# A change to a kernel

A Trainium2 kernel in raw Bass. Each change is traced through the code before it is run; then its result is given, and at the end why.

## The inputs

From the reference program:

~~~python
D_MODEL = 1024
BATCH = 1
SEQ = 512
DEPTH = 1
CHUNK = 64
Q_BLOCK = 128
EPS = 1e-6
POOL_WIDTH = D_MODEL // 4
POOL_WINDOWS = (2, 4, 8, 16)
POOL_GROUPS = len(POOL_WINDOWS)
POOL_GROUP = POOL_WIDTH // POOL_GROUPS
GLA_WIDTH = D_MODEL // 4
GLA_HEADS = 4
GLA_HEAD_DIM = GLA_WIDTH // GLA_HEADS
GLA_GATE_RANK = 16
GLA_TAU = 16.0
FOX_WIDTH = D_MODEL - POOL_WIDTH - GLA_WIDTH
FOX_HEAD_DIM = 64
FOX_HEADS = FOX_WIDTH // FOX_HEAD_DIM
D_FF = ((-(-8 * D_MODEL // 3)) + 255) // 256 * 256
IN_SIZES = (POOL_WIDTH,
            GLA_WIDTH, GLA_WIDTH, GLA_WIDTH, GLA_WIDTH,
            GLA_GATE_RANK,
            FOX_WIDTH, FOX_WIDTH, FOX_WIDTH,
            FOX_HEADS)
IN_WIDTH = sum(IN_SIZES)
MLA_HEADS = 8
MLA_NOPE = 64
MLA_ROPE = 32
MLA_V = 64
MLA_Q_RANK = 384
MLA_KV_RANK = 256
ROPE_BASE = 10000.0
MLA_WIDTH = MLA_HEADS * MLA_V
DSA_HEADS = 8
DSA_HEAD_DIM = 64
DSA_WIDTH = DSA_HEADS * DSA_HEAD_DIM
IDX_HEADS = 8
IDX_DIM = 32
TOPK_MAX = 256
REL_BUCKETS = 32
def setup_inputs(seed=0):
    out = dict(first_inputs(seed))
    for name, value in second_inputs(seed + 1).items():
        if name != "x":
            out[name + "_2"] = value
    return out
def setup_inputs(seed=0):
    import zlib
    import numpy as np
    out = dict(_drawn_inputs(seed))
    spreads = {}
    factors = {'ln1': 3.177,
     'b_a': 3.667,
     'gla_gn': 7.651,
     'ln2': 3.874,
     'norm_g_2': 4.293,
     'g_q_lat_2': 8.0,
     'g_kv_lat_2': 8.0}
    for name, (base, spread) in spreads.items():
        noise = np.random.default_rng([zlib.crc32(name.encode()), seed]).standard_normal(out[name].shape)
        drawn = base * np.exp(spread * noise) if base else spread * noise
        out[name] = __import__('jax').numpy.asarray(drawn.astype(out[name].dtype))
    for name, factor in factors.items():
        out[name] = (out[name] * factor).astype(out[name].dtype)
    return out
~~~

## The kernel

This version passes the check below. Parts that the changes do not touch are left out, as marked.

~~~python
from contextlib import ExitStack
import numpy as np
import concourse.bass as bass
from concourse import mybir
from concourse.alu_op_type import AluOpType as ALU
F32 = mybir.dt.float32
F32R = mybir.dt.float32r
BF16 = mybir.dt.bfloat16
ACT = mybir.ActivationFunctionType
AX = mybir.AxisListType.X
D = 1024
T = 512
NK = D // 128
# ... lines 14 to 20 left out
REL = 640
# ... lines 22 to 24 left out
O_FQ, O_FK, O_FV, O_FF = 1296, 1808, 2320, 2832
P_QL, P_CKV, P_KR, P_ZA = 0, 384, 640, 672
P_QB, P_KB, P_VB, P_ZB = 1184, 1696, 2208, 2720
P_QI, P_KI, P_WI, P_GA, P_GB = 3232, 3488, 3520, 3528, 4552
# ... lines 29 to 37 left out
    def __init__(self, sem, by=1):
        self.sem, self.by, self.n, self.total, self.value = sem, by, 0, 0, {}
    def tick(self, *names):
        self.n += self.by
        for name in names:
            self.value[name] = self.n
        return self.sem, self.by
# ... lines 45 to 48 left out
class Queue:
    def __init__(self, e, counting=False):
        self.e, self.counting, self.passed = e, counting, {}
    def wait_ge(self, *points):
        if self.counting:
            return
        need = {}
        for point in points:
            if point is None:
                continue
            signal, name = point
            value = signal.total if name is None else signal.value[name]
            if value > max(self.passed.get(id(signal), 0), need.get(id(signal), (0, 0))[1]):
                need[id(signal)] = signal, value
        for key, (signal, value) in need.items():
            self.passed[key] = value
            self.e.wait_ge(signal.sem, value)
# ... lines 66 to 71 left out
class Ring:
    def __init__(self, bufs):
        self.bufs, self.free, self.n = bufs, [None] * len(bufs), 0
    def ready(self, count=1):
        return all(self.free[(self.n + i) % len(self.bufs)] != "taken" for i in range(count))
    def take(self):
        i = self.n % len(self.bufs)
        self.n += 1
        free = self.free[i]
        assert free != "taken", "a buffer is taken before it was released"
        self.free[i] = "taken"
        return i, self.bufs[i], free
    def give(self, i, point):
        self.free[i] = point
def weave(main, side, per):
    due = 0.0
    live = True
    rates = per if isinstance(per, list) else [per]
    for n, _ in enumerate(main):
        due += rates[min(n, len(rates) - 1)]
        while live and due >= 1:
            due -= 1
            got = next(side, "end")
            live = got != "end"
            if got == "not yet":
                due = 0.0
    for _ in side:
        pass
def run(gen):
    for _ in gen:
        pass
def chain(*gens):
    for g in gens:
        yield from g
def cols(c0, n=128):
    return tuple(range(c0, c0 + n))
def f32(ap):
    return ap.bitcast(F32)
# ... lines 110 to 114 left out
def build(nc, wall, xT, vecs, wa, wp, relb, cf, cph, coh, cb, scratch, outT):
    plan = []
    ctx = ExitStack()
    with ctx:
        KB = 1024
        place = {"at": 16896}
        def at(name, shape, dt, off):
            return nc.alloc_sbuf_tensor_at(name, shape, dt, offset=off)
        def fixed(name, shape, dt=F32):
            size = int(np.prod(shape[1:])) * (2 if dt == BF16 else 4)
            t = at(name, shape, dt, place["at"])
            place["at"] += (size + 31) // 32 * 32
            return t
        X = fixed("X", [128, NK, T])
        HH = fixed("HH", [128, NK, T], F32R)
        HL = fixed("HL", [128, NK, T], F32R)
        WS = fixed("WS", [128, NST, UT * 128])
# ... lines 132 to 138 stand in the diff
        eps = fixed("eps", [128, 1])
        Rb = fixed("Rb", [128, T])
        Rf_at = place["at"]
# ... lines 142 to 144 left out
        acc1_at = place["at"]
# ... lines 146 to 158 left out
        def sub(name, shape, dt, off):
            return at(name, shape, dt, R + int(off * KB))
# ... lines 161 to 167 left out
        g_kh = sub("g_kh", [128, T], F32, 74)
        g_kt = sub("g_kt", [128, 4, 128], F32, 28)
        g_q = sub("g_q", [128, 2, T], F32, 32)
# ... lines 171 to 185 stand in the diff
        icnt = sub("icnt", [128, 2, T], F32, 84)
        rset = sub("rset", [128, T], F32, 88)
# ... lines 188 to 227 left out
        def signal(name, by=1):
            signals.append(Signal(ctx.enter_context(nc.semaphore(name)), by))
            return signals[-1]
# ... lines 231 to 237 stand in the diff
        w_hi, w_low_v, w_low_g = signal("w_hi"), signal("w_low_v"), signal("w_low_g")
        fill = signal("fill")
        hi, low = signal("hi"), signal("low")
        square, total_v, total_g = signal("square"), signal("total_v"), signal("total_g")
        dense, sums = signal("dense"), signal("sums")
        norm_a, norm_v = signal("norm_a"), signal("norm_v")
# ... lines 244 to 249 stand in the diff
        row_max, neg_max, exps, moved = signal("row_max"), signal("neg_max"), signal("exps"), signal("moved")
        inverse, share = signal("inverse"), signal("share")
        gated_v = signal("gated_v")
        gate_up, merge = signal("gate_up"), signal("merge")
        idx_p, idx_a, idx_v, topk = signal("idx_p"), signal("idx_a"), signal("idx_v"), signal("topk")
        rope, row_p, row_a = signal("rope"), signal("row_p"), signal("row_a")
        last_a, last_v, last_g = signal("last_a"), signal("last_v"), signal("last_g")
# ... lines 257 to 259 left out
        known = set()
# ... lines 261 to 263 left out
        now = {"low": w_low_v, "due": 0.0, "per": 0.0, "product": None}
# ... lines 265 to 267 left out
        def do(kind, **kw):
            steps.append((kind, kw))
# ... lines 270 to 290 left out
        def product(name, mat, k0, column, x, n, out, x0=0, ring=None):
            ring = ring or d_ring
            i, b, free = ring.take()
            part = []
            for k in range(n):
                while (x, x0 + k) not in known:
                    yield "not yet"
                part.append((tile((mat, k0 + k, column)), k))
                if k % 2 == 1 or k == n - 1:
                    do("mm", name=name, tiles=part, n=n, x=x, x0=x0, b=b, free=free)
                    part = []
                    if k < n - 1:
                        go_behind()
                        yield
            now["product"] = name
            ring.give(i, out(b))
            yield
# ... lines 308 to 329 left out
        def scaled(name, dst, k, rows=slice(0, 128), norm=None, free=None):
            def out(b):
                do("scaled", name=name, dst=dst, k=float(k), b=b, norm=norm, free=free)
                known.add(name)
                return out_v(name)
            return out
# ... lines 336 to 373 left out
        for (name, _, dst), b in zip(firsts, early):
            scaled(name, dst, 1.0, norm=norm_a("n1"))(b)
        d_ring.free = [out_v("sm"), out_v("pu0")]
        y_ring.free = [out_v("pu1"), out_v("gk0")]
        fr = slice(32, 40)
        i, t1, free1 = tmp_ring.take()
        j, t2, free2 = sq_ring.take()
# ... lines 381 to 391 left out
        def gla_pair(hp):
            i, t3, free3 = tmp_ring.take()
            do("gla_ref", hp=hp, t3=t3, free=free3)
            yield
            do("gla_qi", hp=hp, t3=t3)
            yield
            do("gla_ki", hp=hp, t3=t3)
            tmp_ring.give(i, gla_a(("ki", hp)))
            yield
            i, t4, free4 = tmp_ring.take()
            do("gla_qe", hp=hp, t4=t4, free=free4)
            yield
            do("gla_kh", hp=hp, t4=t4)
            tmp_ring.give(i, gla_v(("kh", hp)))
            yield
            yield
            i, b, free = t_ring.take()
            do("gla_turn", hp=hp, b=b, free=free)
            t_ring.give(i, gla_a(("kt", hp)))
            yield
            for hl in range(2):
                i, b, free = s_ring.take()
                do("gla_att", hp=hp, hl=hl, b=b, free=free)
                s_ring.give(i, gla_v(("att", hp, hl)))
                yield
            i0, b0, free0 = s_ring.take()
            i1, b1, free1 = s_ring.take()
            do("gla_kv", hp=hp, b=[b0, b1], free=[free0, free1])
            s_ring.give(i0, gla_v(("S", hp)))
            s_ring.give(i1, gla_v(("S", hp)))
            yield
            yield
            i, b, free = y_ring.take()
            j, sq, free_sq = sq_ring.take()
            n, b2, free_b2 = t_ring.take()
            m, t5, free_t5 = tmp_ring.take()
            do("gla_y", hp=hp, b=b, free=free, sq=sq, free_sq=free_sq, b2=b2, free_b2=free_b2, t5=t5, free_t5=free_t5)
            y_ring.give(i, gla_v(("gn", hp)))
            t_ring.give(n, gla_a(("ln", hp)))
            sq_ring.give(j, gla_p(("sum", hp)))
            tmp_ring.give(m, gla_v(("y", hp)))
            known.add(("gla", hp))
            yield
        def gla_out():
            for hp in range(2):
                do("gla_out", hp=hp)
                known.add(("mix", 2 + hp))
            yield
        n1 = norm_a("n1")
# ... lines 441 to 450 left out
        def gate_products():
            for j in range(2):
                yield from product(f"gg{j}", "w_in", 0, cols(O_GG + 128 * j), "h1", NK,
                                   scaled(f"gg{j}", g_g[:, j, :], 0.5, norm=n1))
                swish(f"gg{j}", g_g[:, j, :])
        def pool_out():
            for j in range(2):
                i, b, free = t_ring.take()
                m, t1, free1 = tmp_ring.take()
                do("pool_out", j=j, b=b, free=free, t1=t1, free1=free1)
                t_ring.give(i, pool_a(j))
                tmp_ring.give(m, low(("mix", j)))
                known.add(("mix", j))
                yield
        st_ring = Ring([small[:, 4 * i:4 * i + 4] for i in range(8)])
        def attention(pairs, p_ring, pt_ring):
# ... lines 467 to 472 left out
            def step_b():
# ... lines 474 to 477 left out
                _, pt, free_pt = s["pair"]["pt"]
# ... lines 479 to 483 left out
            def step_c():
                s = to_c.pop(0)
                i, b, free = y_ring.take()
                pt_i, pt, _ = s["pair"]["pt"]
# ... lines 488 to 490 left out
            def step_d():
# ... lines 492 to 495 left out
                else:
                    j, t1, free1 = tmp_ring.take()
# ... lines 498 to 502 left out
            for ready, begin in pairs:
# ... lines 504 to 506 left out
                for hl in range(2):
                    for i in range(4):
# ... lines 509 to 513 left out
                        st_i, st, free_st = st_ring.take()
# ... lines 515 to 528 left out
            while to_share or to_b or to_c or to_d:
# ... lines 530 to 534 left out
                if to_c:
                    step_c()
                    yield
# ... lines 538 to 554 stand in the diff
                   scale=rtok[:, tb:tb + 1], norm=norm_a("n1t"), free=pool_g("end"))
# ... lines 556 to 566 stand in the diff
        gen = gla_products()
        for _ in range(4):
# ... lines 569 to 577 stand in the diff
            def out(b):
                do("add_x", name=name, m=m, b=b)
                return out_v(name)
            return out
        def halve_next(kind, m, free):
            do("halve_next", what=kind, m=m, free=free)
            known.add((kind, m))
        def wo_rest(m):
            def out(b):
                do("add_x", name=("wo", m, 1), m=m, b=b)
                add_square(("n2", m), total_v, X[:, m, :], None, out_v(("wo", m, 1)))
# ... lines 589 to 618 stand in the diff
            t_ring.give(i, norm_a("n2 ln"))
        def gate_out(half, j):
            jj = half * FH + j
# ... lines 622 to 640 left out
        for half in range(2):
            for j in range(FH):
                jj = half * FH + j
                gen = product(("gate", jj), "w_gu", 0, cols(jj * 128), "h2", NK, gate_out(half, j))
# ... lines 645 to 657 left out
        def norm3():
            ready = [total_g(("n3", 7)), total_g(("n3f", 7))]
# ... lines 660 to 663 left out
            m, t1, free1 = tmp_ring.take()
# ... lines 665 to 671 left out
        e_ring.free = d_ring.free + y_ring.free
# ... lines 673 to 681 left out
        gen = product("qi0", "w_in_2", 0, cols(P_QI), "h3", NK,
# ... lines 683 to 690 left out
        d_ring.free, y_ring.free = e_ring.free[0:2], e_ring.free[2:4]
# ... lines 692 to 698 left out
        m1, t1, free1 = tmp_ring.take()
        m2, t2, free2 = tmp_ring.take()
# ... lines 701 to 809 left out
        for _ in range(6):
            next(side)
        i, b, free = t_ring.take()
# ... lines 813 to 831 left out
        def dsa_products(p):
            while not b_ring.ready():
                yield "not yet"
            i, qk, free = b_ring.take()
# ... lines 836 to 841 left out
        def dsa_pair(p):
            i_qk, qk = dsa_in[p]
            z_i, z = gates[f"zb{p}"]
            def begun(hl, i, u):
# ... lines 846 to 884 left out
        for _ in range(3):
            next(side)
        weave(attention([(lambda p=p: p in mla_in and f"za{p}" in gates, lambda p=p: mla_pair(p)) for p in range(4)]
                        + [(lambda p=p: p in dsa_in and f"zb{p}" in gates and dsa_ready(), lambda p=p: dsa_pair(p))
                           for p in range(4)],
                        pc_ring, pt_ring), side, [0.9] * 66 + [0.85])
# ... lines 891 to 914 left out
        i, b, free = t_ring.take()
# ... lines 916 to 925 left out
        def sync_program(q):
            e = q.e
            def load(u):
                if u < NU:
                    if u >= NST:
                        q.wait_ge(split_low(u - NST))
                    e.dma_start(WS[:, u % NST, :], wall[u]).then_inc(*w_in[u % NST].tick(u))
            for kind, s in steps:
                if kind == "start":
                    e.dma_start(V[:, :], vecs).then_inc(*vecs_in.tick())
                    for c in range(NK):
                        e.dma_start(X[:, c, :], xT[:, c, :]).then_inc(*x_in[c].tick())
# ... lines 938 to 944 stand in the diff
                    e.dma_start(wa_sb[:, :], wa).then_inc(*consts_in.tick())
                    e.dma_start(wp_sb[:, :, :], wp).then_inc(*consts_in.tick())
                    e.dma_start(icnt[:, :, :], cph[:, 0:1024].rearrange("p (a n) -> p a n", a=2)).then_inc(
                        *consts_in.tick())
                    e.dma_start(rset[:, :], cph[:, 1024:1536]).then_inc(*consts_in.tick())
                elif kind == "split":
# ... lines 951 to 965 stand in the diff
                        e.dma_start(i_k[32 * g:32 * g + 32, :], i_s[0:32, :]).then_inc(*keys_in.tick())
                elif kind == "row_out":
                    q.wait_ge(row_a(1))
                    e.dma_start(scratch[:, 0, :], brow[:, :]).then_inc(*row_out.tick())
                elif kind == "copy_rows":
                    for hd in s["heads"]:
                        src = scratch[hd:hd + 1, 0, :]
                        src = bass.AP(tensor=src.tensor, offset=src.offset, ap=[[0, 127], [1, REL]])
                        q.wait_ge(row_out())
                        e.dma_start(scratch[hd, 1:128, :], src).then_inc(*copies_out[hd].tick())
                elif kind == "bias_in":
                    hd = s["hd"]
                    src = scratch[hd:hd + 1, 0, :]
                    src = bass.AP(tensor=src.tensor, offset=src.offset + 127, ap=[[REL - 1, 128], [1, T]])
# ... lines 980 to 990 left out
        def tensor_program(q):
# ... lines 992 to 997 left out
            for kind, s in steps:
# ... lines 999 to 1073 left out
                elif kind == "gla_y":
# ... lines 1075 to 1086 left out
                    m.then_inc(*gla_p.tick(("y", hp)))
                    q.wait_ge(gla_a(("square", hp)), s["free_b2"])
                    e.matmul(s["b2"][:, :], gones[:, :], s["sq"][:, :], start=True, stop=True).then_inc(
                        *gla_p.tick(("sum", hp)))
                elif kind == "pool_out":
                    j = s["j"]
                    q.wait_ge(pool_g("end"), s["free"], consts_in())
                    e.matmul(s["b"][:, :], wp_sb[:, j, :], p_d[:, j, :], start=True, stop=True).then_inc(
                        *pool_p.tick(j))
                elif kind in ("logits_fox", "logits_mla", "logits_dsa"):
                    b, i, hl, u = s["b"], s["i"], s["hl"], s["u"]
# ... lines 1098 to 1108 stand in the diff
                        e.matmul(b[:, 0:n], s["qk"][0][:, qs], s["qk"][1][:, 0:n], start=True, stop=False)
                        m = e.matmul(b[:, qs], identb[:, 0, :], identb[:, 2, :], start=False, stop=True)
                    else:
                        q.wait_ge(out_v(f"kb{hd // 2}"), s["free"])
                        e.matmul(b[:, 0:n], s["qk"][r, 0, qs], s["qk"][r, 1, 0:n], start=True, stop=False)
                        if i == 0:
                            m = e.matmul(b[:, qs], identb[:, 0, :], identb[:, 2, :], start=False, stop=True)
# ... lines 1116 to 1119 left out
                    m.then_inc(*logits.tick(u))
# ... lines 1121 to 1160 left out
        def scalar_program(q):
            e = q.e
            for kind, s in steps:
# ... lines 1164 to 1192 left out
                elif kind == "out_tok":
                    q.wait_ge(dense((s["name"], s["tb"])), s["norm"], s["free"])
                    n = 512 if s["name"] == "av" else 256
                    e.activation(s["dst"], s["b"][:, 0:n], ACT.Copy, scale=s["scale"]).then_inc(
                        *out_a.tick((s["name"], s["tb"])))
                elif kind == "forget":
                    bf = V[fr, VEC["b_f"][0]:VEC["b_f"][0] + 1]
                    q.wait_ge(out_v("sm"), s["free1"], vecs_in())
                    e.activation(s["w1"], smz[fr, :], ACT.Abs, bias=bf).then_inc(*forget_a.tick("abs"))
                    q.wait_ge(forget_a("abs"))
# ... lines 1203 to 1208 stand in the diff
                    e.activation(t1[:, :], s["b"][:, :], ACT.Abs, bias=vec("b_a", hp)).then_inc(*gla_a.tick(("abs", hp)))
                    q.wait_ge(gla_a(("abs", hp)))
                    e.activation(t1[:, :], t1[:, :], ACT.Exp, scale=-1.0).then_inc(*gla_a.tick(("gexp", hp)))
# ... lines 1212 to 1229 left out
                elif kind == "gla_turn":
                    q.wait_ge(gla_p(("kt", s["hp"])))
                    e.activation(g_kt[:, :, :].rearrange("p a n -> p (a n)"), s["b"][:, :], ACT.Copy).then_inc(
                        *gla_a.tick(("kt", s["hp"])))
                elif kind == "gla_y":
                    hp = s["hp"]
                    q.wait_ge(gla_p(("y", hp)), s["free_sq"])
                    e.activation(s["sq"][:, :], s["b"][:, :], ACT.Square).then_inc(*gla_a.tick(("square", hp)))
                    q.wait_ge(gla_p(("sum", hp)), s["free_t5"])
                    e.activation(s["t5"][:, :], s["b2"][:, :], ACT.Ln, scale=1.0 / 64, bias=eps[:, :]).then_inc(
                        *gla_a.tick(("ln", hp)))
                    q.wait_ge(gla_a(("ln", hp)))
# ... lines 1242 to 1255 stand in the diff
                    src = s["p"] if kind == "logits_dsa" else s["b"]
                    q.wait_ge(neg_max(u), s["free_p"])
                    e.activation(s["p"][:, 0:n], src[:, 0:n], ACT.Exp, bias=st[:, 0:1], scale=1.0,
                                 accum_out=st[:, 1:2]).then_inc(*exps.tick(u))
                elif kind == "turn":
                    i, hl, pt = s["i"], s["hl"], s["pt"]
                    if hl == 0:
                        dst = strided(pt, turned_at(0, 0) + 128 * i, 640, i + 1)
                    else:
                        dst = strided(pt, turned_at(1, i) + 128 * i, 768, i + 1)
                    q.wait_ge(turned(s["u"]), s["free_pt"], pool_g("end"), gla_v(("bc", 1)))
                    e.activation(dst, s["b"][:, 0:128 * i + 128].rearrange("p (a n) -> p a n", n=128),
                                 ACT.Copy).then_inc(*moved.tick(s["u"]))
# ... lines 1269 to 1275 stand in the diff
                        e.activation(YAH[:, p, :], t1[:, :], ACT.Copy).then_inc(*hi.tick(("ya", p)))
                    else:
                        q.wait_ge(gated_v(s["u"]))
                        e.activation(YBH[:, p, :], t1[:, :], ACT.Copy).then_inc(*hi.tick(("yb", p)))
                elif kind == "halve_next":
                    m = s["m"]
                    scale = vec("ln2", m) if s["what"] == "h2" else rtok[:, 8 + m:9 + m]
                    x_name = ("wo", m, 1) if s["what"] == "h2" else ("down", m, 1)
                    q.wait_ge(out_v(x_name), s["free"], None if s["what"] == "h2" else norm_v("gain"))
                    e.activation(HH[:, m, :], X[:, m, :], ACT.Copy, scale=scale).then_inc(*hi.tick((s["what"], m)))
# ... lines 1286 to 1378 left out
        def vector_program(q):
            e = q.e
            for kind, s in steps:
# ... lines 1382 to 1402 left out
                    e.scalar_tensor_tensor(s["dst"], s["b"][:, :], s["k"], Rb[:, :], ALU.mult, ALU.mult).then_inc(
                        *out_v.tick(s["name"]))
# ... lines 1405 to 1408 left out
                elif kind == "forget":
                    bf = V[fr, VEC["b_f"][0]:VEC["b_f"][0] + 1]
                    w1, w2 = s["w1"], s["w2"]
                    q.wait_ge(out_v("sm"), s["free2"])
                    e.tensor_scalar(w2, smz[fr, :], bf, 0.0, ALU.add, ALU.min).then_inc(*forget_v.tick("min"))
                    q.wait_ge(forget_v("min"), forget_a("ln"))
                    e.tensor_tensor(w2, w2, w1, ALU.subtract).then_inc(*forget_v.tick("log"))
                    q.wait_ge(forget_v("log"), fill("w1"))
                    e.tensor_tensor_scan(F[fr, :], w1, w2, 0.0, ALU.mult, ALU.add).then_inc(*forget_v.tick("sum"))
# ... lines 1418 to 1429 stand in the diff
                    e.tensor_scalar(t2[:, :], s["b"][:, :], vec("b_a", hp), 0.0, ALU.add, ALU.min).then_inc(
                        *gla_v.tick(("min", hp)))
                    q.wait_ge(gla_v(("min", hp)), gla_a(("gln", hp)))
                    e.tensor_tensor(t2[:, :], t2[:, :], t1[:, :], ALU.subtract).then_inc(*gla_v.tick(("log", hp)))
                    q.wait_ge(gla_v(("log", hp)), consts_in())
# ... lines 1435 to 1465 left out
                elif kind == "gla_att":
                    hp, hl = s["hp"], s["hl"]
                    q.wait_ge(gla_p(("att", hp, hl)), fill("g_at"))
                    for par in range(2):
                        o = slice(64 * par, 64 * par + 64)
                        src = s["b"][o, 0:256].rearrange("p (n c) -> p n c", c=64)
                        dst = g_at[o, hl, :, 64 * par:64 * par + 64]
# ... lines 1473 to 1477 left out
                elif kind == "gla_kv":
                    hp = s["hp"]
                    for n in range(7):
                        for hl in range(2):
                            r = slice(64 * hl, 64 * hl + 64)
                            cs = slice(64 * hl, 64 * hl + 64)
                            src = s["b"][n % 2][r, (n // 2) * 128 + 64 * hl:(n // 2) * 128 + 64 * hl + 64]
# ... lines 1485 to 1496 left out
                elif kind == "gla_out":
# ... lines 1498 to 1501 left out
                    q.wait_ge(hi(("mix", 2 + hp)))
                    e.tensor_tensor(ML[:, 2 + hp, :], o, f32(MH[:, 2 + hp, :]), ALU.subtract).then_inc(
# ... lines 1504 to 1510 stand in the diff
                    n, st, u = 128 * (s["i"] + 1), s["st"], s["u"]
                    q.wait_ge(logits(u), s["free_st"])
                    e.tensor_reduce(st[:, 0:1], s["b"][:, 0:n], AX, ALU.max, negate=True).then_inc(*neg_max.tick(u))
                elif kind == "logits_dsa":
                    n, st, u = 128 * (s["i"] + 1), s["st"], s["u"]
                    q.wait_ge(logits(u), bias_in[u[1] % 2](u[1]), s["free_p"], s["free_st"])
                    e.tensor_tensor_reduce(out=s["p"][:, 0:n], in0=s["b"][:, 0:n], in1=s["bias"][u[1]][1][:, 512 - n:512],
                                           scale=1.0, scalar=GONE, op0=ALU.add, op1=ALU.max,
                                           accum_out=st[:, 3:4]).then_inc(*row_max.tick(u))
                    q.wait_ge(row_max(u))
                    e.tensor_scalar(st[:, 0:1], st[:, 3:4], -1.0, None, ALU.mult).then_inc(*neg_max.tick(u))
                elif kind == "share":
                    st, u, n = s["st"], s["u"], 128 * (s["i"] + 1)
# ... lines 1524 to 1573 left out
                elif kind == "norm3":
# ... lines 1575 to 1578 left out
                    q.wait_ge(norm_a("n3 ln2"))
                    e.tensor_tensor(Rb[:, :], Rb[:, :], s["t1"][:, :], ALU.add).then_inc(*norm_v.tick("n3 log"))
                    q.wait_ge(norm_a("n3t ln2"))
# ... lines 1582 to 1588 stand in the diff
                    for n in range(8):
                        r = slice(64, 96) if n < 4 else slice(96, 128)
                        e.tensor_tensor(a_k[n % 4][r, :], t1[64:96, :], t2[64:96, :], ALU.add).then_inc(
                            *rope.tick("end" if n == 7 else ("key", n)))
# ... lines 1593 to 1635 left out
                    e.tensor_tensor(s["dst"][0:64, :], s["b"][r, :], RK[r, :], ALU.mult).then_inc(*out_v.tick(s["name"]))
                elif kind == "mla_q":
                    q.wait_ge(dense(s["name"]), norm_v("lq"), s["free"])
                    e.scalar_tensor_tensor(s["dst"][:, :], s["b"][:, :], 96.0 ** -0.5, RQ[:, :], ALU.mult,
                                           ALU.mult).then_inc(*out_v.tick(s["name"]))
# ... lines 1641 to 1661 left out
        def gpsimd_program(q):
            e = q.e
            before = [None]
            def tick(signal, *names):
                before[0] = signal(names[0])
                return signal.tick(*names)
            for kind, s in steps:
                if kind == "start":
                    q.wait_ge(before[0])
                    e.memset(ones[:, :], 1.0).then_inc(*tick(fill, "ones"))
                    q.wait_ge(before[0])
                    e.memset(eps[:, :], EPS).then_inc(*tick(fill, "eps"))
                elif kind == "split":
                    u = s["u"]
                    if unit_low[u] is w_low_g:
                        q.wait_ge(before[0], w_hi(u))
                        e.tensor_tensor(WL[:, u % NW, :], WS[:, u % NST, :], f32(WH[:, u % NW, :]),
                                        ALU.subtract).then_inc(*tick(w_low_g, u))
                elif kind == "forget":
# ... lines 1681 to 1693 stand in the diff
                        e.memset(b[:, :, 0:16], 0.0).then_inc(*tick(pool_g, ("zero", n)))
                    src, w = p_u, 1
                    span = slice(16, 16 + T)
                    for step in range(4):
                        dst = p_a[step % 2]
                        q.wait_ge(before[0], out_v("pu1"), pool_g(("sub", step - 1)) if step else pool_g(("zero", 2)))
                        e.tensor_tensor(dst[:, :, span], src[:, :, span], src[:, :, 16 - w:16 - w + T],
                                        ALU.add).then_inc(*tick(pool_g, ("sum", step)))
                        w *= 2
                        j, r = step // 2, slice(64 * (step % 2), 64 * (step % 2) + 64)
                        q.wait_ge(before[0], pool_g(("sum", step)), consts_in())
# ... lines 1705 to 1709 left out
                        src = dst
# ... lines 1711 to 1738 left out
        def _(eng):
            sync_program(Queue(eng))
        @block.scalar
        def _(eng):
            scalar_program(Queue(eng))
        @block.vector
        def _(eng):
            vector_program(Queue(eng))
        @block.gpsimd
        def _(eng):
            gpsimd_program(Queue(eng))
        @block.tensor
        def _(eng):
# ... lines 1752 to 1770 left out
def constants():
    p = np.arange(128)
    cf = np.zeros((128, 896), np.float32)
# ... lines 1774 to 1795 left out
def kernel(**inputs):
# ... lines 1797 to 1801 left out
    def give(name, shape, dt):
        ap = nc.dram_tensor(name, shape, dt, kind="ExternalInput").ap()
        order.append(name)
        return ap
# ... lines 1806 to 1812 left out
    cf = give("cf", (128, 896), F32)
# ... lines 1814 to 1816 left out
    scratch = nc.dram_tensor("scratch", (8, 128, REL), F32, kind="Internal").ap()
# ... lines 1818 to 1831 left out
    for name, (at, n) in VEC.items():
# ... lines 1833 to 1849 left out
~~~

## The check

Each version is built for the chip and then run in the instruction-level simulator with its race detector on. The run must end, and the outputs must be finite and agree with the reference within bounds. A version can fail by a data race, a semaphore race, a deadlock, NaN or inf, wrong values, a read of memory that it has not written, or a refusal by the build. The simulator fills memory that was never written with NaN and refuses most reads of bytes that still belong to an earlier tile.

## Change 1, to the kernel above

~~~diff
--- before.py
+++ after.py
@@ -132,7 +132,9 @@
         WH = fixed("WH", [128, NW, UT * 128], F32R)
         WL = fixed("WL", [128, NW, UT * 128], F32R)
         ident = fixed("ident", [128, 128])
+        RT_at = place["at"]
         RT = fixed("RT", [128, T])
+        f_rows = at("f_rows", [24, T], F32, RT_at)
         identb = fixed("identb", [128, 3, 128], BF16)
         ones = fixed("ones", [128, 128])
         V = fixed("V", [128, NVEC])
@@ -171,15 +173,20 @@
         g_k = sub("g_k", [128, 2, T], F32, 36)
         g_g = sub("g_g", [128, 2, T], F32, 40)
         g_v = sub("g_v", [128, 4, 256], F32, 44)
-        f_qk = [sub(f"f_qk{i}", [128, 2, T], F32, 48 + 4 * i) for i in range(2)]
+        f_st = [sub(f"f_st{i}", [128, 2, T], F32, o) for i, o in enumerate((84, 88, 32, 40))]
         f_v = sub("f_v", [128, 4, T], F32, 56)
-        f_lq = sub("f_lq", [128, 2, T], BF16, 64)
-        f_lk = sub("f_lk", [128, 2, T], BF16, 66)
+        f_s1 = [[sub(f"f_s1{i}{hl}", [128, T], F32R, o) for hl, o in enumerate(os)] for i, os in
+                enumerate(((36, 38), (44, 46)))]
+        f_m1 = [[sub(f"f_m1{i}{hl}", [128, T], F32R, o) for hl, o in enumerate(os)] for i, os in
+                enumerate(((76, 78), (80, 82)))]
+        f_s2 = [[sub(f"f_s2{i}{hl}", [128, T], F32R, o) for hl, o in enumerate(os)] for i, os in
+                enumerate(((48, 52), (64, 72)))]
+        f_m2 = [[sub(f"f_m2{i}{hl}", [128, T], F32R, o) for hl, o in enumerate(os)] for i, os in
+                enumerate(((50, 54), (66, 74)))]
         p_d = sub("p_d", [128, 2, T], F32, 68)
         Pb = [sub(f"Pb{i}", [128, T], F32, 68 + 2 * i) for i in range(2)]
         F = sub("F", [128, T], F32, 72)
-        parts = [sub(f"part{j}", [128, T], BF16, 16 + j) for j in range(3)]
-        negs = [sub(f"neg{j}", [128, T], BF16, 19 + j) for j in range(3)]
+        parts = [sub(f"part{j}", [128, T], F32R, 16 + 2 * j) for j in range(3)]
         PT = sub("PT", [128, 2560], F32, 84)
         g_S = sub("g_S", [128, 8, 128], F32, 76)
         g_at = sub("g_at", [128, 2, 4, 128], F32, 80)
@@ -231,7 +238,8 @@
         x_in = [signal(f"x_in{c}", 16) for c in range(NK)]
         w_in = [signal(f"w_in{k}", 16) for k in range(NST)]
         vecs_in, consts_in, rel_in = signal("vecs_in", 16), signal("consts_in", 16), signal("rel_in", 16)
-        forget_in, keys_in, row_out = signal("forget_in", 16), signal("keys_in", 16), signal("row_out", 16)
+        rows_in, forget_in = signal("rows_in", 16), [signal(f"forget_in{i}", 16) for i in range(2)]
+        rope_in, keys_in, row_out = signal("rope_in", 16), signal("keys_in", 16), signal("row_out", 16)
         copies_out = [signal(f"copies_out{h}", 16) for h in range(8)]
         bias_in = [signal(f"bias_in{i}", 16) for i in range(2)]
         y_out = signal("y_out", 16)
@@ -244,6 +252,7 @@
         out_v, out_a = signal("out_v"), signal("out_a")
         tanh, silu = signal("tanh"), signal("silu")
         forget_a, forget_v = signal("forget_a"), signal("forget_v")
+        stack_a, stack_v = signal("stack_a"), signal("stack_v")
         gla_p, gla_a, gla_v = signal("gla_p"), signal("gla_a"), signal("gla_v")
         pool_p, pool_a, pool_g = signal("pool_p"), signal("pool_a"), signal("pool_g")
         logits, turned, mixed = signal("logits"), signal("turned"), signal("mixed")
@@ -538,17 +547,19 @@
                 if to_b:
                     step_b()
                     yield
-        fq_ring = Ring(f_qk)
+        stack_ring = Ring([0, 1])
         fox_in = {}
         def fox_products(p):
-            while not fq_ring.ready():
+            yield from product(f"fq{p}", "w_in", 0, cols(O_FQ + 128 * p), "h1", NK,
+                               scaled(f"fq{p}", f_st[p][:, 0, :], 0.125, norm=n1, free=[pool_g("end")]))
+            yield from product(f"fk{p}", "w_in", 0, cols(O_FK + 128 * p), "h1", NK,
+                               scaled(f"fk{p}", f_st[p][:, 1, :], 1.0, norm=n1, free=[pool_g("end")]))
+        def fox_stack(p):
+            while not stack_ring.ready():
                 yield "not yet"
-            i, qk, free = fq_ring.take()
-            yield from product(f"fq{p}", "w_in", 0, cols(O_FQ + 128 * p), "h1", NK,
-                               scaled(f"fq{p}", qk[:, 0, :], 0.125, norm=n1, free=[free, pool_g("end")]))
-            yield from product(f"fk{p}", "w_in", 0, cols(O_FK + 128 * p), "h1", NK,
-                               scaled(f"fk{p}", qk[:, 1, :], 1.0, norm=n1, free=[free, pool_g("end")]))
-            fox_in[p] = i, qk
+            i, _, free = stack_ring.take()
+            do("stack_fox", p=p, i=i, free=free)
+            fox_in[p] = i
         def fox_v(c2):
             def out(b, tb):
                 do("out_tok", name=f"fv{c2}", tb=tb, dst=f_v[:, tb, c2 * 256:c2 * 256 + 256], b=b,
@@ -556,11 +567,11 @@
                 return out_a((f"fv{c2}", tb))
             yield from product_tok(f"fv{c2}", "w_in", cols(O_FV + 256 * c2, 256), "h1", out)
         def fox_pair(p):
-            i_qk, qk = fox_in[p]
+            i_st = fox_in[p]
             def begun(hl, i, u):
                 if hl == 1 and i == 3:
-                    fq_ring.give(i_qk, logits(u))
-            return {"a": "fox", "p_no": p, "qk": [qk, qk], "begun": begun, "to": "mix", "to_n": 4 + p, "z": None,
+                    stack_ring.give(i_st, logits(u))
+            return {"a": "fox", "p_no": p, "qk": [i_st, i_st], "begun": begun, "to": "mix", "to_n": 4 + p, "z": None,
                     "z_ring": None}
         gla_front(0)
         do("pool_means")
@@ -569,9 +580,11 @@
             next(gen)
         gla_front(1)
         run(gen)
-        run(fox_v(0))
-        run(pool_out())
-        run(fox_products(0))
+        now["low"] = w_low_g
+        do("stack_fill")
+        weave(chain(fox_v(0), pool_out(), fox_products(0), fox_products(1)), chain(gla_pair(0), gla_pair(1)), 1.0)
+        do("stack_fill_late")
+        run(fox_stack(0))
         p_ring, pt_ring = Ring(Pb + [Rf]), Ring([PT])
         hold_h1 = ("wo", 7, 0)
         def add_x(name, m):
@@ -589,30 +602,25 @@
                 halve_next("h2", m, dense(hold_h1))
                 return out_v(("wo", m, 1))
             return out
+        def wo_first(ms):
+            for m in ms:
+                yield from product(("wo", m, 0), "w_o", 0, cols(128 * m), "mix", 4, add_x(("wo", m, 0), m))
         def fox_side():
-            yield from fox_products(1)
             yield from fox_v(1)
             yield from fox_products(2)
-            yield from gate_products()
+            yield from fox_stack(2)
+            yield from wo_first((0, 1))
             yield from fox_products(3)
-            while ("gla", 1) not in known:
-                yield "not yet"
-            yield from gla_out()
-            for m in range(8):
-                yield from product(("wo", m, 0), "w_o", 0, cols(128 * m), "mix", 4, add_x(("wo", m, 0), m))
+            yield from fox_stack(3)
+            yield from wo_first(range(2, 8))
             for m in range(8):
                 yield from product(("wo", m, 1), "w_o", 4, cols(128 * m), "mix", 4, wo_rest(m), x0=4)
             now["low"] = w_low_v
-        def with_rounds(gen, rounds):
-            for x in gen:
-                next(rounds, None)
-                yield x
-            for _ in rounds:
-                yield
-        now["low"] = w_low_g
-        weave(with_rounds(attention([(lambda p=p: p in fox_in, lambda p=p: fox_pair(p)) for p in range(4)],
-                                    p_ring, pt_ring), chain(gla_pair(0), gla_pair(1))),
-              fox_side(), [1.0] * 40 + [0.65])
+        run(gate_products())
+        run(fox_stack(1))
+        run(gla_out())
+        weave(attention([(lambda p=p: p in fox_in, lambda p=p: fox_pair(p)) for p in range(4)], p_ring, pt_ring),
+              fox_side(), 0.8)
         def ffn_norm():
             i, b = column_sums("n2", acc[0], total_v(("n2", 7)))
             do("norm2", b=b)
@@ -938,7 +946,6 @@
                         if c in (0, 2, 4):
                             load(c // 2)
                     e.dma_start(ident[:, :], cf[:, 0:128]).then_inc(*consts_in.tick())
-                    e.dma_start(RT[:, :], cf[:, 128:640]).then_inc(*consts_in.tick())
                     e.dma_start(identb[:, :, :], cb).then_inc(*consts_in.tick())
                     e.dma_start(gmask[:, :], cf[:, 640:768]).then_inc(*consts_in.tick())
                     e.dma_start(gones[:, :], cf[:, 768:896]).then_inc(*consts_in.tick())
@@ -951,15 +958,21 @@
                     load(s["u"] + NST)
                 elif kind == "forget":
                     for j in range(3):
-                        for src, dst, row in ((parts[j], f_lq, 3 + j), (negs[j], f_lk, j)):
-                            for hh in range(2):
-                                q.wait_ge(forget_v(("neg", j)), fill("f_lk"))
-                                e.dma_start(dst[row:row + 97:32, hh, :], src[32 + 4 * hh:36 + 4 * hh, :]).then_inc(
-                                    *forget_in.tick())
+                        q.wait_ge(forget_v(("part", j)))
+                        e.dma_start(f_rows[8 * j:8 * j + 8, :], f32(parts[j][fr, :])).then_inc(*rows_in.tick())
+                elif kind == "stack_fox":
+                    i = s["i"]
+                    for hl in range(2):
+                        hd, o = 2 * s["p"] + hl, 64 - 64 * hl
+                        q.wait_ge(rows_in(), fill(("stack", i, hl)), s["free"])
+                        e.dma_start(f32(f_s2[i][hl][o + 3:o + 6, :]), f_rows[hd:hd + 17:8, :]).then_inc(*forget_in[i].tick())
+                        e.dma_start(f32(f_m2[i][hl][o:o + 3, :]), f_rows[hd:hd + 17:8, :]).then_inc(*forget_in[i].tick(s["p"]))
                 elif kind == "rel_in":
                     q.wait_ge(dense(("down", 7, 1)))
                     e.dma_start(oh[:, :], coh).then_inc(*rel_in.tick())
                     e.dma_start(rbs[:, :], relb).then_inc(*rel_in.tick())
+                    q.wait_ge(forget_in[0](), forget_in[1]())
+                    e.dma_start(RT[:, :], cf[:, 128:640]).then_inc(*rope_in.tick())
                 elif kind == "keys":
                     q.wait_ge(out_v("is"))
                     for g in range(4):
@@ -1098,11 +1111,11 @@
                     n, hd = 128 * (i + 1), u[1]
                     r, qs = slice(64 * hl, 64 * hl + 64), slice(i * 128, i * 128 + 128)
                     if kind == "logits_fox":
-                        fr_ = slice(32 * (hd % 4), 32 * (hd % 4) + 6)
-                        q.wait_ge(out_v(f"fk{hd // 2}"), s["free"])
-                        e.matmul(b[:, 0:n], s["qk"][r, 0, qs], s["qk"][r, 1, 0:n], start=True, stop=False)
-                        q.wait_ge(forget_in())
-                        e.matmul(b[:, 0:n], f_lq[fr_, hd // 4, qs], f_lk[fr_, hd // 4, 0:n], start=False, stop=False)
+                        at_i = s["qk"]
+                        q.wait_ge(stack_v(("keys", hd)), s["free"])
+                        e.matmul(b[:, 0:n], f_s1[at_i][hl][:, qs], f_m1[at_i][hl][:, 0:n], start=True, stop=False)
+                        q.wait_ge(forget_in[at_i](hd // 2))
+                        e.matmul(b[:, 0:n], f_s2[at_i][hl][:, qs], f_m2[at_i][hl][:, 0:n], start=False, stop=False)
                         m = e.matmul(b[:, qs], identb[:, 0, :], identb[:, 1, :], start=False, stop=True)
                     elif kind == "logits_mla":
                         q.wait_ge(out_v(f"uq{hd}"), rope("end"), s["free"])
@@ -1203,6 +1216,15 @@
                     e.activation(s["w1"], s["w1"], ACT.Exp, scale=-1.0).then_inc(*forget_a.tick("exp"))
                     q.wait_ge(forget_a("exp"))
                     e.activation(s["w1"], s["w1"], ACT.Ln, bias=1.0).then_inc(*forget_a.tick("ln"))
+                elif kind == "stack_fox":
+                    i, st = s["i"], f_st[s["p"]]
+                    for hl in range(2):
+                        hd, r, o = 2 * s["p"] + hl, slice(64 * hl, 64 * hl + 64), slice(64 - 64 * hl, 128 - 64 * hl)
+                        q.wait_ge(out_v(f"fk{s['p']}"), s["free"], gla_v(("y", 1)))
+                        e.activation(f_s1[i][hl][r, :], st[r, 0, :], ACT.Copy).then_inc(*stack_a.tick(("q", hd)))
+                        e.activation(f_m1[i][hl][r, :], st[r, 1, :], ACT.Copy).then_inc(*stack_a.tick(("k", hd)))
+                        e.activation(f_m1[i][hl][o, :], st[r, 1, :], ACT.Copy).then_inc(*stack_a.tick(("k2", hd)))
+                        e.activation(f_s2[i][hl][r, :], st[r, 0, :], ACT.Copy).then_inc(*stack_a.tick(("q2", hd)))
                 elif kind == "gla_gate":
                     hp, t1 = s["hp"], s["t1"]
                     q.wait_ge(gla_p(("gate", hp)), s["free1"], vecs_in())
@@ -1242,14 +1264,14 @@
                     e.activation(s["t5"][:, :], s["t5"][:, :], ACT.Exp, scale=-0.5).then_inc(*gla_a.tick(("r", hp)))
                 elif kind == "gla_out":
                     hp = s["hp"]
-                    q.wait_ge(gla_v(("out", hp)), forget_in())
+                    q.wait_ge(gla_v(("out", hp)), rows_in())
                     e.activation(MH[:, 2 + hp, :], g_q[:, hp, :], ACT.Copy).then_inc(*hi.tick(("mix", 2 + hp)))
                 elif kind == "pool_out":
                     j = s["j"]
                     q.wait_ge(pool_p(j), s["free1"])
                     e.activation(s["t1"][:, :], s["b"][:, :], ACT.Copy, scale=vec("pool_scale", j)).then_inc(
                         *pool_a.tick(j))
-                    q.wait_ge(pool_a(j), forget_in())
+                    q.wait_ge(pool_a(j))
                     e.activation(MH[:, j, :], s["t1"][:, :], ACT.Copy).then_inc(*hi.tick(("mix", j)))
                 elif kind in ("logits_fox", "logits_mla", "logits_dsa"):
                     n, st, u = 128 * (s["i"] + 1), s["st"], s["u"]
@@ -1269,7 +1291,7 @@
                 elif kind == "take_y":
                     p, t1 = s["p_no"], s["t1"]
                     if s["a"] == "fox":
-                        q.wait_ge(mixed(s["u"]), gla_v(("y", min(p, 1))))
+                        q.wait_ge(mixed(s["u"]), gla_v(("y", 1)))
                         e.activation(MH[:, 4 + p, :], s["y"][:, :], ACT.Copy).then_inc(*hi.tick(("mix", 4 + p)))
                     elif s["a"] == "mla":
                         q.wait_ge(gated_v(s["u"]), row_out())
@@ -1418,12 +1440,20 @@
                     for j in range(3):
                         q.wait_ge(forget_v(("rest", j - 1)) if j else forget_v("sum"))
                         e.tensor_copy(parts[j][fr, :], F[fr, :]).then_inc(*forget_v.tick(("part", j)))
-                        q.wait_ge(forget_v(("part", j)))
-                        e.tensor_scalar(negs[j][fr, :], parts[j][fr, :], -1.0, None, ALU.mult).then_inc(
-                            *forget_v.tick(("neg", j)))
                         if j < 2:
-                            e.tensor_tensor(F[fr, :], F[fr, :], parts[j][fr, :], ALU.subtract).then_inc(
+                            q.wait_ge(forget_v(("part", j)))
+                            e.tensor_tensor(F[fr, :], F[fr, :], f32(parts[j][fr, :]), ALU.subtract).then_inc(
                                 *forget_v.tick(("rest", j)))
+                elif kind == "stack_fox":
+                    i, st = s["i"], f_st[s["p"]]
+                    for hl in range(2):
+                        hd, r, o = 2 * s["p"] + hl, slice(64 * hl, 64 * hl + 64), slice(64 - 64 * hl, 128 - 64 * hl)
+                        q.wait_ge(stack_a(("q", hd)))
+                        e.tensor_tensor(f_s1[i][hl][o, :], st[r, 0, :], f32(f_s1[i][hl][r, :]), ALU.subtract).then_inc(
+                            *stack_v.tick(("queries", hd)))
+                        q.wait_ge(stack_a(("q2", hd)))
+                        e.tensor_tensor(f_m2[i][hl][r, :], st[r, 1, :], f32(f_m1[i][hl][r, :]), ALU.subtract).then_inc(
+                            *stack_v.tick(("keys", hd)))
                 elif kind == "gla_gate":
                     hp, t1, t2 = s["hp"], s["t1"], s["t2"]
                     q.wait_ge(gla_a(("abs", hp)), s["free2"])
@@ -1504,7 +1534,7 @@
                         *low.tick(("mix", 2 + hp)))
                 elif kind == "pool_out":
                     j = s["j"]
-                    q.wait_ge(hi(("mix", j)))
+                    q.wait_ge(hi(("mix", j)), rows_in())
                     e.tensor_tensor(ML[:, j, :], s["t1"][:, :], f32(MH[:, j, :]), ALU.subtract).then_inc(
                         *low.tick(("mix", j)))
                 elif kind in ("logits_fox", "logits_mla"):
@@ -1582,7 +1612,7 @@
                     e.tensor_tensor(rtok[:, 0:4], rtok[:, 0:4], rtok[:, 4:8], ALU.add).then_inc(*norm_v.tick("n3t log"))
                 elif kind == "keys":
                     t1, t2 = s["t1"], s["t2"]
-                    q.wait_ge(out_v("is"), consts_in(), s["free1"], s["free2"])
+                    q.wait_ge(out_v("is"), rope_in(), s["free1"], s["free2"])
                     e.tensor_tensor(t1[64:96, :], i_s[64:96, :], RT[64:96, :], ALU.mult).then_inc(*rope.tick("cos"))
                     e.tensor_tensor(t2[64:96, :], i_s[96:128, :], RT[96:128, :], ALU.mult).then_inc(*rope.tick("sin"))
                     q.wait_ge(rope("sin"))
@@ -1681,13 +1711,20 @@
                     q.wait_ge(before[0], forget_v("log"))
                     e.memset(s["w1"], 1.0).then_inc(*tick(fill, "w1"))
                     q.wait_ge(before[0])
-                    e.memset(f_lq[:, :, :], 1.0).then_inc(*tick(fill, "f_lq"))
-                    q.wait_ge(before[0])
-                    e.memset(f_lk[:, :, :], 1.0).then_inc(*tick(fill, "f_lk"))
-                    q.wait_ge(before[0])
                     e.memset(g_S[:, :, :], 0.0).then_inc(*tick(fill, "g_S"))
                     q.wait_ge(before[0])
                     e.memset(g_at[:, :, :, :], 0.0).then_inc(*tick(fill, "g_at"))
+                elif kind in ("stack_fill", "stack_fill_late"):
+                    for i, hl in ((1, 1),) if kind == "stack_fill_late" else ((0, 0), (0, 1), (1, 0)):
+                        o = 64 - 64 * hl
+                        q.wait_ge(before[0], gla_p(("y", 1)) if (i, hl) == (1, 1) else pool_g("end"))
+                        e.memset(f32(f_s2[i][hl][o:o + 64, :]), 0.0).then_inc(*tick(fill, ("zero q", i, hl)))
+                        q.wait_ge(before[0])
+                        e.memset(f32(f_m2[i][hl][o:o + 64, :]), 0.0).then_inc(*tick(fill, ("zero k", i, hl)))
+                        q.wait_ge(before[0])
+                        e.memset(f32(f_s2[i][hl][o:o + 6, :]), -1.0).then_inc(*tick(fill, ("minus", i, hl)))
+                        q.wait_ge(before[0])
+                        e.memset(f32(f_m2[i][hl][o:o + 6, :]), 1.0).then_inc(*tick(fill, ("stack", i, hl)))
                 elif kind == "pool_means":
                     for n, b in enumerate((p_u, *p_a)):
                         q.wait_ge(before[0])
~~~

### Trace

1. The hunks, in order.
- `f_rows` [24, T] F32 is a new name over the bytes of `RT`.
- The `sub` map: `f_st` at 84, 88, 32, 40 KB; F32R `f_s1` at 36, 38, 44, 46; `f_m1` at 76 to 82; `f_s2` at 48, 52, 64, 72; `f_m2` at 50, 54, 66, 74; `parts` become F32R at 16, 18, 20; `f_qk`, `f_lq`, `f_lk`, `negs` go.
- New signals `rows_in`, `forget_in[0..1]`, `rope_in`, `stack_a`, `stack_v`.
- `stack_ring`, `fox_stack`; the products write `f_st[p]`.
- Schedule: both GLA pairs are woven before attention, then `stack_fill_late`, `fox_stack(0)`, gates, `fox_stack(1)`, `gla_out`, attention.
- Sync: the `RT` load moves to "rel_in"; `parts` go to `f_rows`, then into `f_s2`, `f_m2`.
- Tensor: `logits_fox` reads the stacked operands.
- Scalar and vector: new "stack_fox"; waits of "gla_out", "pool_out", "take_y", "keys" change.
- GpSimd: new memsets of `f_s2`, `f_m2`.

2. `f_rows` and `RT`. Three DMAs write rows 0-7, 8-15, 16-23, each after `forget_v(("part", j))`; `rows_in()` is the total, 48. The slice `hd:hd + 17:8` gives rows 0, 8, 16 for hd 0 and 7, 15, 23 for hd 7, three rows inside 24, matching `o + 3:o + 6` and `o:o + 3`. The `RT` load waits for both `forget_in` totals, and "keys" waits `rope_in()`. Other readers of `RT`, if any, are in lines left out.

3. `forget_in[i]` counts. Four DMAs per pair, and the name `p` is ticked twice, so the last value stands: p0 64 and p2 128 on slot 0, p1 64 and p3 128 on slot 1. Can p2's increments meet p0's wait? p2's DMAs wait `s["free"]`, the `logits(u)` of p0's last unit, which follows that wait on TensorE. The mixing is excluded.

4. The sum formed. In rows r and o, `f_s1` holds q-high and q-low, `f_m1` holds k-high twice; `f_s2` rows r hold q-high against k-low in `f_m2`. For hl 0, o is 64: rows 64-66 give (-1)·part[key], rows 67-69 give part[query]·1, rows 70-127 are zero. The total is q·k + F[query] − F[key], the sign of the removed `f_lq`/`f_lk` pair. The values agree.

5. Operand legality. Both vector subtractions take `st[r]` and `f32(f_s1[r])` or `f32(f_m1[r])`, which start on the same partition; only the output of the first moves to o. The Trainium skill, "VectorE: DVE Perf Modes", says the back end compares the start partitions of the SBUF inputs, which match here. The DMAs use `f32(...)` on the F32R side, and `f_rows` is F32, so no cast arises. On memsets and DMAs through an F32 view into a tensor that a matmul reads as F32R, the Trainium skill does not say; this stays open.

6. Waits of `logits_fox`. `stack_v(("keys", hd))` follows `stack_a(("q2", hd))`, the last of the four copies, and "queries" precedes "keys" on the vector queue. The memset rows are reached through sync's `fill(("stack", i, hl))` and then `forget_in`. Written data is covered.

7. `f_st[0]`, 84-88 KB, is `icnt`; `f_st[1]`, 88-92, covers `rset` at 88-90. The products are given `free=[pool_g("end")]`. That closes `icnt`. The wait line of "scaled" and the reader of `rset` are left out; the passing "turn" guards these bytes with `gla_v(("bc", 1))`, a vector tick, and `gla_front(1)` precedes these vector writes in step order.

8. `PT` is [128, 2560] F32 at 84 KB, so 84-94 KB, over `f_st[0]` and `f_st[1]`. Is the first "turn" write ordered after the last read of `f_st[1]`? `fox_stack(1)` is now run before attention. The vector reads for hd 2 and 3 stand before every `logits_fox` reduce on the vector queue; that reduce ticks `neg_max(u)`, the Exp waits for it, and "turn" follows through `turned`. The Trainium skill, "PSUM — Partial Sum Buffer", gives the vector and scalar queues as strict FIFO and engine-attached updates as firing on completion, so the order is carried by that chain.

9. Fills over older tenants. (0,0), (0,1) at 48-56 and (1,0) at 64-68 wait `pool_g("end")`, the guard the old `f_qk` and `f_v` writes had. (1,1) at 72 (`F`, later `g_qe`) and 74 (`g_kh`) waits `gla_p(("y", 1))`, which follows `gla_turn` of pair 1 on TensorE; the vector reads of `F` lie before GLA. Both hold.

10. Scalar "stack_fox" overwrites `g_k` (36-40), `g_v` (44-48), `g_S` (76-80), `g_at` (80-84) and `g_kh`'s neighbours after `gla_v(("y", 1))`, which follows `gla_p(("y", 1))`. Slot reuse waits `s["free"]`. The vector writes inherit both through `stack_a`.

11. `f_st[2]` is 32-36 KB, the bytes of `g_q`. The last readers of `g_q` after the change:
- scalar "gla_out": `e.activation(MH[:, 2 + hp, :], g_q[:, hp, :], ACT.Copy).then_inc(*hi.tick(("mix", 2 + hp)))`;
- vector "gla_out": `q.wait_ge(hi(("mix", 2 + hp)))`, then the subtraction.
The writer `fq2` is a vector "scaled" step, issued in `fox_side`, after `run(gla_out())`. The vector queue has already passed `hi(("mix", 3))` by then, so both scalar reads are complete; its own read of `o` precedes on the same queue, and the vector "share" steps between wait `exps(u)`, whose Exp waited for a later `neg_max(u)`. The write is ordered.

12. `f_st[3]` is 40-44 KB, `g_g`. The gates now run before `gla_out`, whose vector step consumes `g_g` (lines left out), and `fq3` comes later on the vector queue. `swish` finishes before that consumer. Ordered by the same argument.

13. `parts` at 16-22 KB. The moved waits: vector "pool_out" and scalar "gla_out" now wait `rows_in()`. Scalar "pool_out" drops `forget_in()` and writes `MH[:, j]` unguarded. The offsets of `MH` and `ML` are left out, so whether that write meets `parts` cannot be settled from the print. `ML[:, 2 + hp]` inherits the guard through `hi`.

14. "take_y" now waits `gla_v(("y", 1))`, issued before attention: stricter and satisfiable.

15. Deadlock. In the first weave `pool_out` and `gla_pair` share `t_ring` and `tmp_ring`; each take is given back before its yield except `t3`, `t4`, held across yields, while `pool_out` takes and gives at once; ring sizes are left out. `fox_stack(2)` yields "not yet" until p0's unit (1, 3) gives slot 0, and attention needs p2 only after p1. On GpSimd, `stack_fill_late` waits `gla_p(("y", 1))`, an earlier step, and all split steps feeding earlier products stand before it. `wo_first` needs mix 0-3, all known by then. `hold_h1` still follows `fk3`. No cycle appears.

16. Weighing. No printed line leads to a failure. Open points rest on unseen lines: the dropped wait in scalar "pool_out" and the ring sizes; the F32-view writes into F32R tensors stay open because the skill does not say. The riskiest new access is the `fq2` write over `g_q`, closed by `q.wait_ge(hi(("mix", 2 + hp)))` on the vector queue, with `PT` over `f_st[1]` next. The forecast is a pass; a race on reused bytes is the likeliest alternative.

Verdict before the run: it passes the check (chance of passing: 57 in 100).

### Result

The version passed the check. It also gave the right result on a Trainium2 chip.

## Why change 1 passed

A near version failed with a semaphore race:

~~~text
SemaphoreRace: SP (I-267) increments semaphore 115:forget_in from 64 to 80 and is not ordered after PE (I-5433)'s wait for it >= 64, which can be met by SP (I-257) (incremented it to 16), SP (I-258) (incremented it to 32), SP (I-260) (incremented it to 48), SP (I-261) (incremented it to 64) and also by SP (I-258) (incremented it to 32), SP (I-260) (incremented it to 48), SP (I-261) (incremented it to 64) and this update: on hardware the wait may pass after either.
~~~

From that version to this one:

~~~diff
--- before.py
+++ after.py
@@ -239,5 +239,5 @@
         w_in = [signal(f"w_in{k}", 16) for k in range(NST)]
         vecs_in, consts_in, rel_in = signal("vecs_in", 16), signal("consts_in", 16), signal("rel_in", 16)
-        rows_in, forget_in = signal("rows_in", 16), signal("forget_in", 16)
+        rows_in, forget_in = signal("rows_in", 16), [signal(f"forget_in{i}", 16) for i in range(2)]
         rope_in, keys_in, row_out = signal("rope_in", 16), signal("keys_in", 16), signal("row_out", 16)
         copies_out = [signal(f"copies_out{h}", 16) for h in range(8)]
@@ -966,11 +966,11 @@
                         hd, o = 2 * s["p"] + hl, 64 - 64 * hl
                         q.wait_ge(rows_in(), fill(("stack", i, hl)), s["free"])
-                        e.dma_start(f32(f_s2[i][hl][o + 3:o + 6, :]), f_rows[hd:hd + 17:8, :]).then_inc(*forget_in.tick())
-                        e.dma_start(f32(f_m2[i][hl][o:o + 3, :]), f_rows[hd:hd + 17:8, :]).then_inc(*forget_in.tick(s["p"]))
+                        e.dma_start(f32(f_s2[i][hl][o + 3:o + 6, :]), f_rows[hd:hd + 17:8, :]).then_inc(*forget_in[i].tick())
+                        e.dma_start(f32(f_m2[i][hl][o:o + 3, :]), f_rows[hd:hd + 17:8, :]).then_inc(*forget_in[i].tick(s["p"]))
                 elif kind == "rel_in":
                     q.wait_ge(dense(("down", 7, 1)))
                     e.dma_start(oh[:, :], coh).then_inc(*rel_in.tick())
                     e.dma_start(rbs[:, :], relb).then_inc(*rel_in.tick())
-                    q.wait_ge(forget_in())
+                    q.wait_ge(forget_in[0](), forget_in[1]())
                     e.dma_start(RT[:, :], cf[:, 128:640]).then_inc(*rope_in.tick())
                 elif kind == "keys":
@@ -1115,5 +1115,5 @@
                         q.wait_ge(stack_v(("keys", hd)), s["free"])
                         e.matmul(b[:, 0:n], f_s1[at_i][hl][:, qs], f_m1[at_i][hl][:, 0:n], start=True, stop=False)
-                        q.wait_ge(forget_in(hd // 2))
+                        q.wait_ge(forget_in[at_i](hd // 2))
                         e.matmul(b[:, 0:n], f_s2[at_i][hl][:, qs], f_m2[at_i][hl][:, 0:n], start=False, stop=False)
                         m = e.matmul(b[:, qs], identb[:, 0, :], identb[:, 1, :], start=False, stop=True)
~~~

The weak place is the count of the DMAs that carry `f_rows` into `f_s2` and `f_m2`. Each pair issues four, 16 each, so a pair adds 64. `run(fox_stack(0))` and `run(fox_stack(1))` both stand before attention and take fresh slots of `stack_ring`, so `s["free"]` is `None` and p1's DMAs wait on no logits matmul.

With one `forget_in`, p0's wait is `>= 64` and p1's first DMA lifts it from 64 to 80. This fits the message: I-267, the fifth increment, is that DMA, and I-5433, TensorE's wait for 64, is `q.wait_ge(forget_in(hd // 2))` for pair 0. Three DMAs of p0 plus I-267 also make 64, with I-257 not landed.

The rule is in the Trainium skill, "DMA: Bandwidth & Descriptors": DMAs in flight on one semaphore can fill each other's count, so each in-flight slot needs its own semaphore.

This version keeps it with `[signal(f"forget_in{i}", 16) for i in range(2)]` and `q.wait_ge(forget_in[at_i](hd // 2))`. Slot 0 reaches 64 from p0 alone. p2's DMAs wait `s["free"]`, the `logits(u)` given by `stack_ring.give(i_st, logits(u))` at `hl == 1 and i == 3`, ticked by a matmul issued after that wait. Slot 1 does the same for p1 and p3. The `RT` load over `f_rows` waits both totals, 128 each. The near version on a chip: not run.

The trace in hindsight. Step 3 decided it: the counts 64 and 128 per slot hold, and it closed p2 against p0 through `s["free"]`. It did not name p1 against p0, a pair that the second semaphore separates. Step 4's total is inexact: the stacked rows form q-high·k-high, q-low·k-high and q-high·k-low, and leave out q-low·k-low; the outputs still agreed within bounds. Steps 7, 9, 12, 13 and 15 rested partly on left-out lines or offsets: the wait of "scaled", the reader of `rset`, the consumer of `g_g`, the places of `MH` and `ML`, and the ring sizes. The result settles the open doubts for these inputs: the build accepted the `f32(...)` memsets and DMAs into F32R tensors, the detector reported no race at the scalar "pool_out" write that lost its wait, and the rings did not deadlock.

To carry over. When a change issues DMAs for two ring slots ahead of their consumer, check that a wait on a DMA semaphore can be met only by that slot's own DMAs. One semaphore per slot gives that, when the slot's reuse is ordered after the wait or after the increments that the wait counted; so does one shared semaphore whose later DMAs are all ordered in that way.
